# A change to a kernel

A Trainium2 kernel in raw Bass for eight cores. Each change is traced through the code before it is run; then its result is given, and at the end why.

## The inputs

From the reference program:

~~~python
D_MODEL = 2048
BATCH = 1
SEQ = 256
DEPTH = 1
D_MIX = D_MODEL
D_CONV = D_MIX // 2
CONV_GROUPS = 16
CONV_WIDTH = 3
D_MLSTM = D_MIX - D_CONV
MLSTM_HEADS = 4
MLSTM_HEAD_DIM = D_MLSTM // MLSTM_HEADS
MLSTM_CHUNK = 64
N_KEYS = 128
N_EXPERTS = N_KEYS * N_KEYS
PEER_HEADS = 8
PEER_TOPK = 16
D_KEY = 256
PEER_BLOCK = 128
EPS = 1e-6
D_IN_PROJ = 3 * D_CONV + 4 * D_MLSTM + 2 * MLSTM_HEADS
kernel_name = "hymba_conv_mlstm_peer_layer"
_drawn_inputs = setup_inputs
def setup_inputs(seed: int = 0) -> dict:
    key = jax.random.key(seed)
    ks = jax.random.split(key, 16)
    f32 = jnp.float32
    nrm = lambda k, shape, s: jax.random.normal(k, shape, f32) * s
    x = jax.random.normal(ks[0], (BATCH, SEQ, D_MODEL), f32)
    norm_mix_g = 1.0 + nrm(ks[1], (DEPTH, D_MODEL), 0.02)
    w_in = nrm(ks[2], (DEPTH, D_MODEL, D_IN_PROJ), D_MODEL ** -0.5)
    b_igate = nrm(ks[3], (DEPTH, MLSTM_HEADS), 0.1)
    b_fgate = jnp.linspace(3.0, 6.0, MLSTM_HEADS, dtype=f32)[None, :] + nrm(ks[4], (DEPTH, MLSTM_HEADS), 0.1)
    conv_w = nrm(ks[5], (DEPTH, CONV_WIDTH, D_CONV), CONV_WIDTH ** -0.5)
    mlstm_norm_g = 1.0 + nrm(ks[6], (DEPTH, D_MLSTM), 0.02)
    w_out = nrm(ks[7], (DEPTH, D_MIX, D_MODEL), D_MIX ** -0.5)
    norm_ffn_g = 1.0 + nrm(ks[8], (DEPTH, D_MODEL), 0.02)
    w_query = nrm(ks[9], (DEPTH, D_MODEL, PEER_HEADS * D_KEY), D_MODEL ** -0.5)
    sub_keys_1 = nrm(ks[10], (DEPTH, N_KEYS, D_KEY // 2), (D_KEY // 2) ** -0.5)
    sub_keys_2 = nrm(ks[11], (DEPTH, N_KEYS, D_KEY // 2), (D_KEY // 2) ** -0.5)
    expert_u = nrm(ks[12], (DEPTH, N_EXPERTS, D_MODEL), D_MODEL ** -0.5)
    expert_v = nrm(ks[13], (DEPTH, N_EXPERTS, D_MODEL), PEER_HEADS ** -0.5)
    norm_final_g = 1.0 + nrm(ks[14], (D_MODEL,), 0.02)
    return {"x": x, "norm_mix_g": norm_mix_g, "w_in": w_in, "b_igate": b_igate,
            "b_fgate": b_fgate, "conv_w": conv_w, "mlstm_norm_g": mlstm_norm_g,
            "w_out": w_out, "norm_ffn_g": norm_ffn_g, "w_query": w_query,
            "sub_keys_1": sub_keys_1, "sub_keys_2": sub_keys_2, "expert_u": expert_u,
            "expert_v": expert_v, "norm_final_g": norm_final_g}
def setup_inputs(seed=0):
    import zlib
    import numpy as np
    out = dict(_drawn_inputs(seed))
    spreads = {}
    factors = {'b_igate': 200.0, 'mlstm_norm_g': 11.384, 'norm_final_g': 21.516, 'norm_ffn_g': 11.915}
    for name, (base, spread) in spreads.items():
        noise = np.random.default_rng([zlib.crc32(name.encode()), seed]).standard_normal(out[name].shape)
        drawn = base * np.exp(spread * noise) if base else spread * noise
        out[name] = __import__('jax').numpy.asarray(drawn.astype(out[name].dtype))
    for name, factor in factors.items():
        out[name] = (out[name] * factor).astype(out[name].dtype)
    return out
~~~

## The kernel

This version passes the check below. Parts that the changes do not touch are left out, as marked.

~~~python
from contextlib import ExitStack
import concourse.bass as bass
from concourse import mybir
ALU = mybir.AluOpType
ACT = mybir.ActivationFunctionType
AX_X = mybir.AxisListType.X
F32 = mybir.dt.float32
U32 = mybir.dt.uint32
P = 128
CORES = 8
EPS = 1e-6
LOWEST = -3.4028234663852886e38
FAR = 1e30
EXP_FLOOR = -200.0
T, D = 256, 2048
OWN = T // CORES
C = D // P
UC = C // 2
NH, DH = 4, 256
DC, DM = 1024, 1024
NK, DK = 128, 128
PH, TOPK = 8, 16
HALF = TOPK // 2
BLOCK = D // 4
UW = 2048
MATRICES = (("q", 8), ("k", 8), ("cx", 8), ("cc", 8), ("v", 8), ("cb", 8), ("o", 8), ("out", 16),
            ("query0", 8), ("query1", 8))
FIRST = {}
WEIGHT_TILES = 0
# ... lines 30 to 32 left out
SLOTS = 16
SMALL = {}
SMALL_W = 0
# ... lines 36 to 39 left out
def hybrid_layer(nc, x, small, gains, weights, expert_u, expert_v, out):
    with ExitStack() as ctx:
        def sb(name, shape, dt=F32):
            return ctx.enter_context(nc.sbuf_tensor(name, shape, dt))
        def sem(name):
            return ctx.enter_context(nc.semaphore(name))
# ... lines 46 to 50 left out
        G = work[:, 0:D]
        GT = work[:, D:2 * D].rearrange("p (k m) -> p k m", m=P)
# ... lines 53 to 59 left out
        part = lambda name: smalls[:, SMALL[name]]
        same_token, iota16 = part("same_token"), place[:, 0:TOPK]
        g_mix, start, causal = part("g_mix"), part("start"), part("causal")
        taps = part("taps").rearrange("p (w m) -> p w m", w=3)
# ... lines 64 to 66 left out
        Z, E, LF, F_SUM, A, ONES, VALID = (rows[:, i, :] for i in range(7))
        SEEN_BIAS = rows[:, 3, :]
# ... lines 69 to 72 left out
        mixT = sb("mixT", [P, C, OWN])
        x1, xn2, u_nat = G[:, 0:BLOCK], G[:, BLOCK:2 * BLOCK], G[:, 3 * BLOCK:4 * BLOCK]
        xn2T = G[:, 2 * BLOCK:3 * BLOCK].rearrange("p (c m) -> p c m", m=P)
        mixer = work[:, D:2 * D].rearrange("p (i n) -> p i n", n=T)
        by_channel = lambda ap: ap.rearrange("p (m t) -> p m t", m=DC // P)
        uT = by_channel(work[:, D:D + 2 * T])
        conv_y, conv_t = by_channel(mixer[:, 2, :]), by_channel(mixer[:, 3, :])
        cb_sb, h_sb, sig_o = (mixer[:, i, :] for i in range(4, 7))
        stat = sb("stat", [P, 32])
        col = lambda i, n=1: stat[:, i:i + n]
        X_SQ, X_MS, X_ROOT, X_INV, X_TMP = (col(2 * i, 2) for i in range(5))
        M_MAX, F_OWN, M_T, LIMIT, NQ, DEN = (col(10 + i) for i in range(6))
        SQ, MS, ROOT, INV, TMP, WARM, EPS_COL = (col(16 + i) for i in range(7))
        area = x_nat[:, :, :].rearrange("p a d -> p (a d)")
        taken = [0]
        def after_window(words):
            taken[0] += words
            assert taken[0] <= 2 * D
            return area[:, taken[0] - words:taken[0]]
        pairs = lambda n: after_window(2 * n).rearrange("p (s n) -> p s n", s=2)
        scores, left = pairs(NK), pairs(T)
        cand = after_window(T)
        top_v, top_i, top_f = pairs(TOPK), pairs(TOPK).bitcast(U32), pairs(TOPK)
        best_v, best_i = after_window(TOPK), after_window(TOPK).bitcast(U32)
        half_i, half_f, found = pairs(TOPK).bitcast(U32), pairs(TOPK), pairs(TOPK)
        match = after_window(2 * TOPK * TOPK).rearrange("p (s k a) -> p s k a", s=2, a=TOPK)
        idx_f = after_window(TOPK)
        gate, dots, acts = pairs(TOPK), pairs(TOPK), pairs(TOPK)
        total = after_window(2)
        spread = after_window(2 * TOPK * OWN).rearrange("p (g k t) -> p g k t", g=2, t=OWN)
        idx, v_idx = sb("idx", [P, 2, TOPK], U32), sb("v_idx", [P, 2, TOPK], U32)
        unused = after_window(TOPK)
        products = [xnT[:, i * UC:(i + 1) * UC, :].rearrange("p k t -> p (k t)") for i in range(2)]
        ps = ctx.enter_context(nc.psum_tensor("ps", [P, 8, 512], F32))
        flat = ps[:, :, :].rearrange("p b n -> p (b n)")
        chunks = flat.rearrange("p (k t) -> p k t", t=T)
        x_rep = flat[:, 0:D]
        gathered = [sem(f"gathered{s}") for s in range(SLOTS)]
        landed = [sem(f"landed{s}") for s in range(SLOTS)]
        x_landed = [sem(f"x_landed{a}") for a in range(2)]
        small_landed, gains_landed, out_stored = sem("small_landed"), sem("gains_landed"), sem("out_stored")
        constants, own_taken, own_copied = sem("constants"), sem("own_taken"), sem("own_copied")
        gains_spread, gains_copied = sem("gains_spread"), sem("gains_copied")
        tile_used, dotted, summed = sem("tile_used"), sem("dotted"), sem("summed")
        dve_step, warm = sem("dve_step"), sem("warm")
        x_squared, x_mean, x_root, x_inv, xs_dve, xs_act = (
            sem("x_squared"), sem("x_mean"), sem("x_root"), sem("x_inv"), sem("xs_dve"), sem("xs_act"))
        x_turned, xnT_dve, xnT_act = sem("x_turned"), sem("xnT_dve"), sem("xnT_act")
        gate_w_ready, gates_done, gate_act, gate_dve = (
            sem("gate_w_ready"), sem("gates_done"), sem("gate_act"), sem("gate_dve"))
        q_copied, q_turned, qT_ready = sem("q_copied"), sem("q_turned"), sem("qT_ready")
        G_copied, G_turned, GT_ready, S_done, sw_ready, sw_turned, swT_ready = (
            sem("G_copied"), sem("G_turned"), sem("GT_ready"), sem("S_done"), sem("sw_ready"),
            sem("sw_turned"), sem("swT_ready"))
        sx_done, sxT_ready, h_ready, h_squared, h_mean, h_root = (
            sem("sx_done"), sem("sxT_ready"), sem("h_ready"), sem("h_squared"), sem("h_mean"),
            sem("h_root"))
        cx_copied, u_ready, u_turned, uT_ready = (
            sem("cx_copied"), sem("u_ready"), sem("u_turned"), sem("uT_ready"))
        cb_copied, cb_turned, conv_ready = (
            sem("cb_copied"), sem("cb_turned"), sem("conv_ready"))
        o_ready, ml_ready, ml_turned, mix_ready = (
            sem("o_ready"), sem("ml_ready"), sem("ml_turned"), sem("mix_ready"))
        x1_ready, squared, sum_done, root_done, xn2_ready, xn2_turned, xn2T_ready, rep_done = (
            sem("x1_ready"), sem("squared"), sem("sum_done"), sem("root_done"),
            sem("xn2_ready"), sem("xn2_turned"), sem("xn2T_ready"), sem("rep_done"))
        s_done, s_copied, soft_in, soft_out, idx_ready, acts_ready, v_idx_ready, spread_ready = (
            sem("s_done"), sem("s_copied"), sem("soft_in"), sem("soft_out"), sem("idx_ready"), sem("acts_ready"),
            sem("v_idx_ready"), sem("spread_ready"))
        out_ready = sem("out_ready")
        def slot(n):
            return n % SLOTS
        def wait_landed(eng, n):
            if n < WEIGHT_TILES:
                eng.wait_ge(landed[slot(n)], 16 * (n // SLOTS + 1))
            else:
                eng.wait_ge(gathered[slot(n)], 16 * ((n - WEIGHT_TILES) // SLOTS + 1))
        def u_tile(g, k):
            return WEIGHT_TILES + TOPK * g + k
        def v_tile(g, k):
            return u_tile(g, k) + 2 * TOPK
        def last_of(name):
            return FIRST[name] + dict(MATRICES)[name]
        def free_slot(eng, n):
            before = n - SLOTS
            if before < 0:
                return
            if before < WEIGHT_TILES:
                eng.wait_ge(tile_used, before + 1)
                return
            m = before - WEIGHT_TILES
            if m < 2 * TOPK:
                eng.wait_ge(dotted, m + 1)
            else:
                eng.wait_ge(summed, m - 2 * TOPK + 1)
        with nc.Block() as block:
            @block.sync
            def _(sp):
                for a in range(2):
                    sp.dma_start(x_nat[:, a, :], x[a * P:(a + 1) * P, :]).then_inc(x_landed[a], 16)
                for n in range(WEIGHT_TILES):
                    free_slot(sp, n)
                    sp.dma_start(ring[:, slot(n), :], weights[n]).then_inc(landed[slot(n)], 16)
                sp.wait_ge(out_ready, 1)
                sp.dma_start(out, x1).then_inc(out_stored, 16)
                sp.wait_ge(out_stored, 16)
            @block.gpsimd
            def _(pool):
                pool.memset(ident, 0.0).then_inc(constants, 1)
                pool.iota(place[:, :], [[1, T]], base=0, channel_multiplier=0,
                          allow_small_or_imprecise_dtypes=True).then_inc(constants, 1)
                pool.wait_ge(constants, 2)
                pool.affine_select(out=ident, in_=ident, compare_op=ALU.not_equal, fill=1.0, base=0,
                                   pattern=[[-1, P]], channel_multiplier=1).then_inc(constants, 1)
                pool.wait_ge(small_landed, 16)
                for g in range(2):
                    src = part("gate_w").rearrange("p (k n) -> p k n", k=C)[:, :, g * NH:(g + 1) * NH]
                    nc.gpsimd.tensor_copy(gate_w[:, g, :, :].rearrange("p k (h t) -> p k h t", h=NH),
                                          src.unsqueeze(3).broadcast_to([P, C, NH, OWN])).then_inc(gate_w_ready, 1)
                for g in range(2):
                    for k in range(TOPK):
                        if k % HALF == 0:
                            pool.wait_ge(idx_ready, 2 * g + k // HALF + 1)
                        n = u_tile(g, k)
                        free_slot(pool, n)
                        pool.indirect_dma_start(
                            ring[:, slot(n), :], None, expert_u,
                            bass.IndirectOffsetOnAxis(ap=idx[:, g, k:k + 1], axis=0))\
                            .then_inc(gathered[slot(n)], 16)
                for g in range(2):
                    pool.wait_ge(v_idx_ready, g + 1)
                    for k in range(TOPK):
                        n = v_tile(g, k)
                        free_slot(pool, n)
                        pool.indirect_dma_start(
                            ring[:, slot(n), :], None, expert_v,
                            bass.IndirectOffsetOnAxis(ap=v_idx[:, g, k:k + 1], axis=0),
                            bounds_check=NK * NK - 1, oob_is_err=False).then_inc(gathered[slot(n)], 16)
            @block.tensor
            def _(pe):
                def weight_tile(n):
                    wait_landed(pe, n)
                    return ring[:, slot(n), :]
                def project(name, lhs, groups, bank):
                    rows_of, width = P // groups, 1024 // groups
                    for i in range(8):
                        w = weight_tile(FIRST[name] + i)
                        for kk in range(2):
                            k = 2 * i + kk
                            for g in range(groups):
                                last = nc.tensor.matmul(
                                    ps[g * rows_of:(g + 1) * rows_of, bank, 0:width], lhs(k, g),
                                    w[:, kk * 1024 + g * width:kk * 1024 + (g + 1) * width],
                                    start=k == 0, stop=k == C - 1)
                        last.then_inc(tile_used, 1)
                own = lambda k, g: xnT[:, k, T - OWN:T]
                own_and_before = lambda k, g: xnT[:, k, T - 64:T]
                pe.wait_ge(constants, 3)
                pe.wait_ge(x_landed[1], 16)
                for b in range(4):
                    last = nc.tensor.matmul(ps[b * OWN:(b + 1) * OWN, 7, :], ident[:, P - OWN:P],
                                            x_nat[:, 1, b * BLOCK:(b + 1) * BLOCK], start=True, stop=True)
                last.then_inc(own_taken, 1)
                pe.wait_ge(xs_dve, 1)
                pe.wait_ge(xs_act, 1)
                pe.wait_ge(own_copied, 1)
                for k in range(C):
                    for a in range(2):
                        last = nc.tensor.transpose(chunks[:, k, a * P:(a + 1) * P], x_nat[:, a, k * P:(k + 1) * P], ident)
                    if k % 2 == 1:
                        last.then_inc(x_turned, 1)
                pe.wait_ge(gate_w_ready, 2)
                for g in range(2):
                    for k in range(C):
                        if g == 0 and k % 2 == 0:
                            pe.wait_ge((xnT_dve, xnT_act)[k // 2 % 2], k // 4 * 2 + 2)
                        last = nc.tensor.matmul(ps[:, 0, g * T:(g + 1) * T], gate_w[:, g, k, :], xnT[:, k, :],
                                                start=k == 0, stop=k == C - 1)
                    last.then_inc(gates_done, 1)
                pe.wait_ge(gains_landed, 16)
                for i in range(2):
                    last = nc.tensor.matmul(ps[:, 2 + i, :], gain_rows[:, 2 * BLOCK:], gain_rows[:, i * BLOCK:(i + 1) * BLOCK],
                                            start=True, stop=True)
                last.then_inc(gains_spread, 1)
                project("q", own, NH, 1)
                pe.wait_ge(q_copied, 1)
                for c in range(2):
                    last = nc.tensor.transpose(ps[:, 1, T + c * P:T + (c + 1) * P], q_sb[:, c * P:(c + 1) * P], ident)
                last.then_inc(q_turned, 1)
                def turn_G(j):
                    pe.wait_ge(G_copied, j + 1)
                    if j >= 2:
                        pe.wait_ge(GT_ready, j - 1)
                    for c in range(4):
                        last = nc.tensor.transpose(ps[:, 2 + j % 2, c * P:(c + 1) * P],
                                                   G[:, j * BLOCK + c * P:j * BLOCK + (c + 1) * P], ident)
                    last.then_inc(G_turned, 1)
                pe.wait_ge(qT_ready, 1)
                pe.wait_ge(gains_copied, 2)
                for j in range(4):
                    for c in range(2):
# ... lines 274 to 282 left out
                for k in range(C):
                    if k % 4 == 0:
                        pe.wait_ge(GT_ready, k // 4 + 1)
                    last = nc.tensor.matmul(ps[:, 1, 0:T], GT[:, k, :], xnT[:, k, :], start=k == 0, stop=k == C - 1)
                last.then_inc(S_done, 1)
                project("cx", own_and_before, 2, 2)
                project("cc", own_and_before, 2, 3)
                pe.wait_ge(sw_ready, 1)
                for a in range(2):
                    last = nc.tensor.transpose(ps[:, 1, T + a * P:T + (a + 1) * P], sw[:, a * P:(a + 1) * P], ident)
                last.then_inc(sw_turned, 1)
                pe.wait_ge(swT_ready, 1)
                for k in range(C):
                    for a in range(2):
                        last = nc.tensor.matmul(ps[:, 4 + k // 4, k % 4 * P:(k % 4 + 1) * P],
                                                x_nat[:, a, k * P:(k + 1) * P], swT[:, a, :],
                                                start=a == 0, stop=a == 1)
                    if k % 4 == 3:
                        last.then_inc(sx_done, 1)
                pe.wait_ge(u_ready, 1)
                for c in range(4):
                    last = nc.tensor.transpose(ps[:, 2, c * P:(c + 1) * P], u_nat[:, c * P:(c + 1) * P], ident)
                last.then_inc(u_turned, 1)
                pe.wait_ge(sxT_ready, 4)
                project("v", lambda k, h: sxT[:, k, h * OWN:(h + 1) * OWN], NH, 0)
                project("cb", own, NH, 1)
                project("o", own, NH, 3)
                pe.wait_ge(cb_copied, 1)
                for c in range(2):
                    last = nc.tensor.transpose(ps[:, 1, T + c * P:T + (c + 1) * P], cb_sb[:, c * P:(c + 1) * P], ident)
                last.then_inc(cb_turned, 1)
                pe.wait_ge(conv_ready, 1)
                for k in range(C):
                    if k == C // 2:
                        pe.wait_ge(ml_ready, 1)
                        for c in range(2):
                            last = nc.tensor.transpose(ps[:, 3, T + c * P:T + (c + 1) * P],
                                                       sig_o[:, c * P:(c + 1) * P], ident)
                        last.then_inc(ml_turned, 1)
                        pe.wait_ge(mix_ready, 1)
                    w = weight_tile(FIRST["out"] + k)
                    for b in range(4):
                        last = nc.tensor.matmul(ps[b * OWN:(b + 1) * OWN, 4, :], mixT[:, k, :],
                                                w[:, b * BLOCK:(b + 1) * BLOCK], start=k == 0, stop=k == C - 1)
                    last.then_inc(tile_used, 1)
                def sum_blocks(r):
                    pe.wait_ge(squared, r + 1)
                    nc.tensor.matmul(ps[:, 5, 0:1], same_token, SQ, start=True, stop=True).then_inc(sum_done, 1)
                sum_blocks(0)
                pe.wait_ge(xn2_ready, 1)
                for c in range(4):
                    last = nc.tensor.transpose(ps[:, 6, c * P:(c + 1) * P], xn2[:, c * P:(c + 1) * P], ident)
                last.then_inc(xn2_turned, 1)
                for b in range(4):
                    last = nc.tensor.matmul(ps[:, b, :], same_token[b * OWN:(b + 1) * OWN, :],
                                            xn2[b * OWN:(b + 1) * OWN, :], start=True, stop=True)
                last.then_inc(rep_done, 1)
                pe.wait_ge(xn2T_ready, 1)
                for g in range(2):
                    project(f"query{g}", lambda k, h: xn2T[:, k % 4, k // 4 * OWN:(k // 4 + 1) * OWN], NH, 4 + g)
                    pe.wait_ge(q_copied, g + 2)
                    for c in range(2):
                        last = nc.tensor.transpose(ps[:, 4 + g, T + c * P:T + (c + 1) * P],
                                                   q_sb[:, c * P:(c + 1) * P], ident)
                    last.then_inc(q_turned, 1)
                    pe.wait_ge(qT_ready, g + 2)
                    for s in range(2):
                        last = nc.tensor.matmul(ps[:, 7 - g, s * NK:(s + 1) * NK], qT[:, s, :], keys[:, s, :],
                                                start=True, stop=True)
                    last.then_inc(s_done, 1)
                nc.tensor.matmul(ps[:, 4, :], ident, x1, start=True, stop=False, skip_group_check=True)
                for g in range(2):
                    pe.wait_ge(spread_ready, g + 1)
                    for k in range(TOPK):
                        v = weight_tile(v_tile(g, k))
                        for b in range(4):
                            last = nc.tensor.matmul(ps[b * OWN:(b + 1) * OWN, 4, :], spread[:, g, k, :],
                                                    v[:, b * BLOCK:(b + 1) * BLOCK], start=False,
                                                    stop=g == 1 and k == TOPK - 1, skip_group_check=True)
                        last.then_inc(summed, 1)
                sum_blocks(1)
            @block.scalar
            def _(act):
                act.dma_start(smalls[:, :], small).then_inc(small_landed, 16)
                act.dma_start(gain_rows, gains).then_inc(gains_landed, 16)
                act.wait_ge(warm, 1)
                nc.scalar.activation(WARM, WARM, ACT.Sqrt).then_inc(warm, 1)
                for a in range(2):
                    act.wait_ge(x_landed[a], 16)
                    nc.scalar.activation(xnT[:, a * UC:(a + 1) * UC, :].rearrange("p k t -> p (k t)"), x_nat[:, a, :], ACT.Square,
                                         accum_out=X_SQ[:, a:a + 1]).then_inc(x_squared, 1)
                act.wait_ge(x_mean, 1)
                nc.scalar.activation(X_ROOT, X_MS, ACT.Sqrt).then_inc(x_root, 1)
                act.wait_ge(x_inv, 1)
                act.wait_ge(own_taken, 1)
                nc.scalar.activation(x_nat[:, 1, :], x_nat[:, 1, :], ACT.Copy, scale=X_INV[:, 1:2]).then_inc(xs_act, 1)
                act.wait_ge(small_landed, 16)
                for k in range(C):
                    if k // 2 % 2 == 1:
                        act.wait_ge(x_turned, k // 2 + 1)
                        nc.scalar.activation(xnT[:, k, :], chunks[:, k, :], ACT.Copy, scale=g_mix[:, k:k + 1])\
                            .then_inc(xnT_act, 1)
                act.wait_ge(gate_dve, 1)
                nc.scalar.activation(E, E, ACT.Exp, scale=-1.0).then_inc(gate_act, 1)
                act.wait_ge(gate_dve, 2)
                nc.scalar.activation(E, E, ACT.Ln).then_inc(gate_act, 1)
                act.wait_ge(gate_dve, 3)
                nc.scalar.activation(LIMIT, M_T, ACT.Exp, scale=-1.0).then_inc(gate_act, 1)
                nc.scalar.activation(E, A, ACT.Exp).then_inc(gate_act, 1)
                act.wait_ge(gains_spread, 1)
# ... lines 393 to 396 left out
                for j in range(4):
                    act.wait_ge(tile_used, FIRST["k"] + 2 * (j + 1))
                    nc.scalar.activation(G[:, j * BLOCK:(j + 1) * BLOCK], ps[:, 4 + j, :], ACT.Copy, scale=DH ** -0.5)\
                        .then_inc(G_copied, 1)
                act.wait_ge(sw_turned, 1)
# ... lines 402 to 407 left out
                                     ps[:, 2, :].rearrange("p (c b t) -> p c b t", c=4, b=2), ACT.Copy)\
                    .then_inc(uT_ready, 1)
                act.wait_ge(h_ready, 1)
                nc.scalar.activation(q_sb[:, :], h_sb, ACT.Square, accum_out=SQ).then_inc(h_squared, 1)
                act.wait_ge(h_mean, 1)
                nc.scalar.activation(ROOT, MS, ACT.Sqrt).then_inc(h_root, 1)
                act.wait_ge(tile_used, last_of("cb"))
                nc.scalar.activation(cb_sb, ps[:, 1, 0:T], ACT.Copy).then_inc(cb_copied, 1)
                act.wait_ge(tile_used, last_of("o"))
                nc.scalar.activation(sig_o, ps[:, 3, 0:DH], ACT.Sigmoid).then_inc(o_ready, 1)
                act.wait_ge(o_ready, 1)
                nc.scalar.activation(WARM, WARM, ACT.Sqrt)
                def root_of_mean(r):
                    act.wait_ge(sum_done, r + 1)
                    nc.scalar.activation(ROOT, ps[:, 5, 0:1], ACT.Sqrt, scale=1.0 / D, bias=EPS_COL).then_inc(root_done, 1)
                act.wait_ge(x1_ready, 1)
                nc.scalar.activation(xn2, x1, ACT.Square, accum_out=SQ).then_inc(squared, 1)
                root_of_mean(0)
                for g in range(2):
                    act.wait_ge(tile_used, last_of(f"query{g}"))
                    nc.scalar.activation(q_sb[:, :], ps[:, 4 + g, 0:T], ACT.Copy).then_inc(q_copied, 1)
                    act.wait_ge(s_done, g + 1)
                    nc.scalar.activation(scores[:, :, :].rearrange("p s n -> p (s n)"), ps[:, 7 - g, 0:2 * NK], ACT.Copy)\
                        .then_inc(s_copied, 1)
                    act.wait_ge(soft_in, g + 1)
                    nc.scalar.activation(gate[:, g, :], gate[:, g, :], ACT.Exp).then_inc(soft_out, 1)
                for g in range(2):
                    act.wait_ge(dotted, TOPK * (g + 1))
                    nc.scalar.activation(acts[:, g, :], dots[:, g, :], ACT.Gelu).then_inc(acts_ready, 1)
                nc.scalar.activation(WARM, WARM, ACT.Sqrt)
                act.wait_ge(summed, 2 * TOPK)
                nc.scalar.activation(xn2, ps[:, 4, :], ACT.Square, accum_out=SQ).then_inc(squared, 1)
                root_of_mean(1)
            @block.vector
            def _(dve):
                steps = [0]
                def chain(ins):
                    steps[0] += 1
                    ins.then_inc(dve_step, 1)
                    dve.wait_ge(dve_step, steps[0])
                def inverse_root(ms, root, inv, tmp):
                    chain(nc.vector.reciprocal(inv, root))
                    chain(nc.vector.scalar_tensor_tensor(out=tmp, in0=inv, scalar=-0.5, in1=inv, op0=ALU.mult, op1=ALU.mult))
                    chain(nc.vector.tensor_tensor(tmp, tmp, ms, ALU.mult))
                    chain(nc.vector.scalar_tensor_tensor(out=inv, in0=tmp, scalar=1.5, in1=inv, op0=ALU.add, op1=ALU.mult))
                nc.vector.memset(WARM, 1.0).then_inc(warm, 1)
                nc.vector.memset(EPS_COL, EPS)
                chain(nc.vector.memset(ONES, 1.0))
                dve.wait_ge(own_taken, 1)
                nc.vector.tensor_copy(x_own[:, :], ps[:, 7, :]).then_inc(own_copied, 1)
                dve.wait_ge(x_squared, 2)
                nc.vector.tensor_scalar(X_MS, X_SQ, 1.0 / D, EPS, ALU.mult, ALU.add).then_inc(x_mean, 1)
                dve.wait_ge(x_mean, 1)
                dve.wait_ge(x_root, 1)
# ... lines 462 to 475 left out
                dve.wait_ge(gates_done, 2)
                chain(nc.vector.tensor_scalar(Z, ps[:, 0, T:2 * T], part("b_f"), None, ALU.add))
                nc.vector.scalar_tensor_tensor(out=E, in0=Z, scalar=-1.0, in1=Z, op0=ALU.mult, op1=ALU.max)\
                    .then_inc(gate_dve, 1)
                chain(nc.vector.scalar_tensor_tensor(out=A, in0=ps[:, 0, 0:T], scalar=part("b_i"), in1=SEEN_BIAS,
                                                     op0=ALU.add, op1=ALU.add))
                dve.wait_ge(gate_act, 1)
                nc.vector.tensor_scalar(E, E, 1.0, None, ALU.add).then_inc(gate_dve, 1)
                dve.wait_ge(gate_act, 2)
                chain(nc.vector.scalar_tensor_tensor(out=LF, in0=Z, scalar=0.0, in1=E, op0=ALU.min, op1=ALU.subtract))
# ... lines 486 to 503 left out
                dve.wait_ge(sw_ready, 1)
                chain(nc.vector.tensor_reduce(NQ, sw[:, :], AX_X, ALU.add))
                chain(nc.vector.scalar_tensor_tensor(out=DEN, in0=NQ, scalar=-1.0, in1=NQ, op0=ALU.mult, op1=ALU.max))
                chain(nc.vector.tensor_tensor(DEN, DEN, LIMIT, ALU.max))
# ... lines 508 to 516 left out
                def tap(w, dst):
                    return nc.vector.tensor_tensor(dst, uT[:, :, 30 + w:30 + w + OWN],
                                                   taps[:, w, :].unsqueeze(2).broadcast_to([P, 8, OWN]), ALU.mult)
                dve.wait_ge(uT_ready, 1)
                chain(tap(0, conv_y))
                for w in (1, 2):
                    chain(tap(w, conv_t))
                    chain(nc.vector.tensor_tensor(conv_y, conv_y, conv_t, ALU.add))
                dve.wait_ge(tile_used, last_of("v"))
                nc.vector.tensor_scalar(h_sb, ps[:, 0, 0:DH], DEN, None, ALU.mult).then_inc(h_ready, 1)
                dve.wait_ge(h_squared, 1)
                nc.vector.tensor_scalar(MS, SQ, 1.0 / DH, EPS, ALU.mult, ALU.add).then_inc(h_mean, 1)
                dve.wait_ge(h_mean, 1)
                dve.wait_ge(h_root, 1)
                inverse_root(MS, ROOT, INV, TMP)
                dve.wait_ge(cb_turned, 1)
                nc.vector.tensor_tensor(mixT[:, 0:8, :].rearrange("p (g c) t -> p g c t", c=2),
                                        ps[:, 1, T:2 * T].rearrange("p (c g t) -> p g c t", c=2, g=NH),
                                        conv_y.rearrange("p (g c) t -> p g c t", c=2), ALU.mult)\
                    .then_inc(conv_ready, 1)
                dve.wait_ge(o_ready, 1)
                nc.vector.scalar_tensor_tensor(out=sig_o, in0=h_sb, scalar=INV, in1=sig_o,
                                               op0=ALU.mult, op1=ALU.mult).then_inc(ml_ready, 1)
                dve.wait_ge(ml_turned, 1)
                nc.vector.tensor_tensor(mixT[:, 8:16, :].rearrange("p (h c) t -> p c h t", c=2),
                                        ps[:, 3, T:2 * T].rearrange("p (c h t) -> p c h t", c=2, h=NH),
                                        g_ml.unsqueeze(3).broadcast_to([P, 2, NH, OWN]), ALU.mult).then_inc(mix_ready, 1)
                def inverse_root_of_mean(r):
                    dve.wait_ge(root_done, r + 1)
                    chain(nc.vector.tensor_scalar(MS, ps[:, 5, 0:1], 1.0 / D, EPS, ALU.mult, ALU.add))
                    chain(nc.vector.reciprocal(INV, ROOT))
                    chain(nc.vector.scalar_tensor_tensor(out=TMP, in0=INV, scalar=MS, in1=INV, op0=ALU.mult, op1=ALU.mult))
                    chain(nc.vector.tensor_scalar(TMP, TMP, -0.5, 1.5, ALU.mult, ALU.add))
                dve.wait_ge(tile_used, last_of("out"))
                nc.vector.tensor_tensor(x1, ps[:, 4, :], x_own[:, :], ALU.add).then_inc(x1_ready, 1)
                dve.wait_ge(squared, 1)
                dve.wait_ge(gains_copied, 2)
                chain(nc.vector.tensor_tensor(xn2, x1, g_ffn[:, :], ALU.mult))
                inverse_root_of_mean(0)
                nc.vector.tensor_scalar(xn2, xn2, INV, TMP, ALU.mult, ALU.mult).then_inc(xn2_ready, 1)
                dve.wait_ge(xn2_turned, 1)
                nc.vector.tensor_copy(xn2T[:, :, :].rearrange("p c m -> p (c m)"), ps[:, 6, :]).then_inc(xn2T_ready, 1)
                def top8(groups):
                    for src, values, places, _ in groups:
                        last = nc.vector.max(values[:, 0:HALF], src)
                    chain(last)
                    for src, values, places, _ in groups:
                        last = nc.vector.max_index(places[:, 0:HALF], values[:, 0:HALF], src)
                    return last
                def next8(groups):
                    for src, values, _, spare in groups:
                        last = nc.vector.match_replace(spare, values[:, 0:HALF], src, LOWEST)
                    chain(last)
                    for _, values, _, spare in groups:
                        last = nc.vector.max(values[:, HALF:], spare)
                    chain(last)
                    for _, values, places, spare in groups:
                        last = nc.vector.max_index(places[:, HALF:], values[:, HALF:], spare)
                    return last
                def experts_of(g, i):
                    ks = slice(i * HALF, (i + 1) * HALF)
                    spots = [P, 2, HALF, TOPK]
                    nc.vector.tensor_scalar(half_i[:, 0, ks], best_i[:, ks], 4, None, ALU.logical_shift_right)
                    chain(nc.vector.tensor_scalar(half_i[:, 1, ks], best_i[:, ks], 15, None, ALU.bitwise_and))
# ... lines 581 to 583 left out
                    chain(nc.vector.tensor_tensor(match[:, :, ks, :], match[:, :, ks, :],
                                                  top_f.unsqueeze(2).broadcast_to(spots), ALU.mult))
                    chain(nc.vector.tensor_reduce(found[:, :, ks], match[:, :, ks, :], AX_X, ALU.add))
                    chain(nc.vector.scalar_tensor_tensor(out=idx_f[:, ks], in0=found[:, 0, ks], scalar=float(NK),
                                                         in1=found[:, 1, ks], op0=ALU.mult, op1=ALU.add))
                    nc.vector.tensor_copy(idx[:, g, ks], idx_f[:, ks]).then_inc(idx_ready, 1)
                def query_turned(g):
                    dve.wait_ge(q_turned, g + 2)
                    nc.vector.tensor_copy(qT[:, :, :].rearrange("p c m -> p (c m)"), ps[:, 4 + g, T:2 * T])\
                        .then_inc(qT_ready, 1)
                def choose(g):
# ... lines 595 to 609 left out
                    dve.wait_ge(soft_out, g + 1)
                    chain(nc.vector.tensor_reduce(total[:, g:g + 1], gate[:, g, :], AX_X, ALU.add))
                    chain(nc.vector.reciprocal(total[:, g:g + 1], total[:, g:g + 1]))
                    chain(nc.vector.tensor_scalar(gate[:, g, :], gate[:, g, :], total[:, g:g + 1], None, ALU.mult))
                def dot(g, k):
                    n = u_tile(g, k)
                    done = TOPK * g + k
                    if done >= 2:
                        dve.wait_ge(dotted, done - 1)
                    wait_landed(dve, n)
                    u = ring[:, slot(n), :]
                    nc.vector.scalar_tensor_tensor(out=products[k % 2], in0=u, scalar=1.0, in1=x_rep, op0=ALU.mult, op1=ALU.mult,
                                                   accum_out=dots[:, g, k:k + 1]).then_inc(dotted, 1)
                def weigh(g):
                    dve.wait_ge(acts_ready, g + 1)
                    chain(nc.vector.tensor_tensor(acts[:, g, :], acts[:, g, :], gate[:, g, :], ALU.mult))
                    chain(nc.vector.tensor_scalar(unused, acts[:, g, :], 0.0, float(NK * NK), ALU.is_equal, ALU.mult))
                    nc.vector.tensor_tensor(v_idx[:, g, :], unused, idx[:, g, :], ALU.add).then_inc(v_idx_ready, 1)
                    nc.vector.tensor_tensor(spread[:, g, :, :], acts[:, g, :].unsqueeze(2).broadcast_to([P, TOPK, OWN]),
                                            same_token[:, 0:OWN].unsqueeze(1).broadcast_to([P, TOPK, OWN]), ALU.mult)\
                        .then_inc(spread_ready, 1)
                query_turned(0)
                choose(0)
                query_turned(1)
                choose(1)
                dve.wait_ge(rep_done, 1)
                for g in range(2):
                    for k in range(TOPK):
                        dot(g, k)
                    weigh(g)
                dve.wait_ge(squared, 2)
                chain(nc.vector.tensor_tensor(x1, ps[:, 4, :], g_final[:, :], ALU.mult))
                inverse_root_of_mean(1)
                nc.vector.tensor_scalar(x1, x1, INV, TMP, ALU.mult, ALU.mult).then_inc(out_ready, 1)
def build_program():
    nc = bass.Bass("TRN2", target_bir_lowering=False)
    dram = lambda name, shape, kind="ExternalInput": nc.dram_tensor(name, shape, F32, kind=kind).ap()
    hybrid_layer(nc, dram("x_window", (T, D)), dram("small", (P, SMALL_W)), dram("gains", (4, 2 * BLOCK + P)),
                 dram("weights", (WEIGHT_TILES, P, UW)), dram("expert_u", (NK * NK, D)), dram("expert_v", (NK * NK, D)),
                 dram("out", (P, BLOCK), "ExternalOutput"))
    return nc
def kernel(x, norm_mix_g, w_in, b_igate, b_fgate, conv_w, mlstm_norm_g, w_out, norm_ffn_g, w_query, sub_keys_1,
           sub_keys_2, expert_u, expert_v, norm_final_g):
    import numpy as np
    from concourse.bass_utils import run_bass_kernel_spmd
    arr = lambda a: np.asarray(a)
    x, w_in, w_out, w_query = arr(x)[0], arr(w_in)[0], arr(w_out)[0], arr(w_query)[0]
    def two_chunks(w):
        return w.reshape(8, 2, P, 1024).transpose(0, 2, 1, 3).reshape(8, P, UW)
# ... lines 659 to 668 left out
    shared = {
        "g_mix": chunk_cols(arr(norm_mix_g)[0]),
        "gate_w": w_in[:, -2 * NH:].reshape(C, P, 2 * NH).transpose(1, 0, 2).reshape(P, -1),
        "b_i": by_head(arr(b_igate)[0]), "b_f": by_head(arr(b_fgate)[0]),
        "same_token": (token[:, None] == token[None, :]).astype(np.float32),
        "taps": arr(conv_w)[0].reshape(3, DC // P, P).transpose(2, 0, 1).reshape(P, -1),
        "g_ml": arr(mlstm_norm_g)[0].reshape(NH, 2, P).transpose(2, 1, 0).reshape(P, -1),
# ... lines 676 to 692 left out
~~~

## The check

Each version is built for the chip and then run in the instruction-level simulator with its race detector on. The run must end, and the outputs must be finite and agree with the reference within bounds. A version can fail by a data race, a semaphore race, a deadlock, NaN or inf, wrong values, a read of memory that it has not written, or a refusal by the build. The simulator fills memory that was never written with NaN and refuses most reads of bytes that still belong to an earlier tile.

## Change 1, to the kernel above

~~~diff
--- before.py
+++ after.py
@@ -83,6 +83,7 @@
         X_SQ, X_MS, X_ROOT, X_INV, X_TMP = (col(2 * i, 2) for i in range(5))
         M_MAX, F_OWN, M_T, LIMIT, NQ, DEN = (col(10 + i) for i in range(6))
         SQ, MS, ROOT, INV, TMP, WARM, EPS_COL = (col(16 + i) for i in range(7))
+        SQ_LATE = col(24)
         area = x_nat[:, :, :].rearrange("p a d -> p (a d)")
         taken = [0]
         def after_window(words):
@@ -111,6 +112,7 @@
         landed = [sem(f"landed{s}") for s in range(SLOTS)]
         x_landed = [sem(f"x_landed{a}") for a in range(2)]
         small_landed, gains_landed, out_stored = sem("small_landed"), sem("gains_landed"), sem("out_stored")
+        rest_stored = sem("rest_stored")
         constants, own_taken, own_copied = sem("constants"), sem("own_taken"), sem("own_copied")
         gains_spread, gains_copied = sem("gains_spread"), sem("gains_copied")
         tile_used, dotted, summed = sem("tile_used"), sem("dotted"), sem("summed")
@@ -139,7 +141,8 @@
         s_done, s_copied, soft_in, soft_out, idx_ready, acts_ready, v_idx_ready, spread_ready = (
             sem("s_done"), sem("s_copied"), sem("soft_in"), sem("soft_out"), sem("idx_ready"), sem("acts_ready"),
             sem("v_idx_ready"), sem("spread_ready"))
-        out_ready = sem("out_ready")
+        y_squared, y_sum_done, y_root_done, out_ready = (
+            sem("y_squared"), sem("y_sum_done"), sem("y_root_done"), sem("out_ready"))
         def slot(n):
             return n % SLOTS
         def wait_landed(eng, n):
@@ -174,8 +177,9 @@
                     free_slot(sp, n)
                     sp.dma_start(ring[:, slot(n), :], weights[n]).then_inc(landed[slot(n)], 16)
                 sp.wait_ge(out_ready, 1)
-                sp.dma_start(out, x1).then_inc(out_stored, 16)
+                sp.dma_start(out[:, 0:T], x1[:, 0:T]).then_inc(out_stored, 16)
                 sp.wait_ge(out_stored, 16)
+                sp.wait_ge(rest_stored, 16)
             @block.gpsimd
             def _(pool):
                 pool.memset(ident, 0.0).then_inc(constants, 1)
@@ -325,10 +329,8 @@
                         last = nc.tensor.matmul(ps[b * OWN:(b + 1) * OWN, 4, :], mixT[:, k, :],
                                                 w[:, b * BLOCK:(b + 1) * BLOCK], start=k == 0, stop=k == C - 1)
                     last.then_inc(tile_used, 1)
-                def sum_blocks(r):
-                    pe.wait_ge(squared, r + 1)
-                    nc.tensor.matmul(ps[:, 5, 0:1], same_token, SQ, start=True, stop=True).then_inc(sum_done, 1)
-                sum_blocks(0)
+                pe.wait_ge(squared, 1)
+                nc.tensor.matmul(ps[:, 5, 0:1], same_token, SQ, start=True, stop=True).then_inc(sum_done, 1)
                 pe.wait_ge(xn2_ready, 1)
                 for c in range(4):
                     last = nc.tensor.transpose(ps[:, 6, c * P:(c + 1) * P], xn2[:, c * P:(c + 1) * P], ident)
@@ -360,7 +362,9 @@
                                                     v[:, b * BLOCK:(b + 1) * BLOCK], start=False,
                                                     stop=g == 1 and k == TOPK - 1, skip_group_check=True)
                         last.then_inc(summed, 1)
-                sum_blocks(1)
+                pe.wait_ge(y_squared, 2)
+                nc.tensor.matmul(ps[:, 5, 0:1], same_token, SQ_LATE, start=True, stop=False)
+                nc.tensor.matmul(ps[:, 5, 0:1], same_token, SQ, start=False, stop=True).then_inc(y_sum_done, 1)
             @block.scalar
             def _(act):
                 act.dma_start(smalls[:, :], small).then_inc(small_landed, 16)
@@ -417,12 +421,10 @@
                 nc.scalar.activation(sig_o, ps[:, 3, 0:DH], ACT.Sigmoid).then_inc(o_ready, 1)
                 act.wait_ge(o_ready, 1)
                 nc.scalar.activation(WARM, WARM, ACT.Sqrt)
-                def root_of_mean(r):
-                    act.wait_ge(sum_done, r + 1)
-                    nc.scalar.activation(ROOT, ps[:, 5, 0:1], ACT.Sqrt, scale=1.0 / D, bias=EPS_COL).then_inc(root_done, 1)
                 act.wait_ge(x1_ready, 1)
                 nc.scalar.activation(xn2, x1, ACT.Square, accum_out=SQ).then_inc(squared, 1)
-                root_of_mean(0)
+                act.wait_ge(sum_done, 1)
+                nc.scalar.activation(ROOT, ps[:, 5, 0:1], ACT.Sqrt, scale=1.0 / D, bias=EPS_COL).then_inc(root_done, 1)
                 for g in range(2):
                     act.wait_ge(tile_used, last_of(f"query{g}"))
                     nc.scalar.activation(q_sb[:, :], ps[:, 4 + g, 0:T], ACT.Copy).then_inc(q_copied, 1)
@@ -436,8 +438,11 @@
                     nc.scalar.activation(acts[:, g, :], dots[:, g, :], ACT.Gelu).then_inc(acts_ready, 1)
                 nc.scalar.activation(WARM, WARM, ACT.Sqrt)
                 act.wait_ge(summed, 2 * TOPK)
-                nc.scalar.activation(xn2, ps[:, 4, :], ACT.Square, accum_out=SQ).then_inc(squared, 1)
-                root_of_mean(1)
+                nc.scalar.activation(xn2[:, 0:T], ps[:, 4, 0:T], ACT.Square, accum_out=SQ).then_inc(y_squared, 1)
+                act.wait_ge(y_sum_done, 1)
+                nc.scalar.activation(ROOT, ps[:, 5, 0:1], ACT.Sqrt, scale=1.0 / D, bias=EPS_COL).then_inc(y_root_done, 1)
+                act.wait_ge(out_ready, 2)
+                act.dma_start(out[:, T:], x1[:, T:]).then_inc(rest_stored, 16)
             @block.vector
             def _(dve):
                 steps = [0]
@@ -541,9 +546,10 @@
                 nc.vector.tensor_tensor(mixT[:, 8:16, :].rearrange("p (h c) t -> p c h t", c=2),
                                         ps[:, 3, T:2 * T].rearrange("p (c h t) -> p c h t", c=2, h=NH),
                                         g_ml.unsqueeze(3).broadcast_to([P, 2, NH, OWN]), ALU.mult).then_inc(mix_ready, 1)
-                def inverse_root_of_mean(r):
-                    dve.wait_ge(root_done, r + 1)
+                def inverse_root_of_mean(summed_up, rooted):
+                    dve.wait_ge(summed_up, 1)
                     chain(nc.vector.tensor_scalar(MS, ps[:, 5, 0:1], 1.0 / D, EPS, ALU.mult, ALU.add))
+                    dve.wait_ge(rooted, 1)
                     chain(nc.vector.reciprocal(INV, ROOT))
                     chain(nc.vector.scalar_tensor_tensor(out=TMP, in0=INV, scalar=MS, in1=INV, op0=ALU.mult, op1=ALU.mult))
                     chain(nc.vector.tensor_scalar(TMP, TMP, -0.5, 1.5, ALU.mult, ALU.add))
@@ -552,7 +558,7 @@
                 dve.wait_ge(squared, 1)
                 dve.wait_ge(gains_copied, 2)
                 chain(nc.vector.tensor_tensor(xn2, x1, g_ffn[:, :], ALU.mult))
-                inverse_root_of_mean(0)
+                inverse_root_of_mean(sum_done, root_done)
                 nc.vector.tensor_scalar(xn2, xn2, INV, TMP, ALU.mult, ALU.mult).then_inc(xn2_ready, 1)
                 dve.wait_ge(xn2_turned, 1)
                 nc.vector.tensor_copy(xn2T[:, :, :].rearrange("p c m -> p (c m)"), ps[:, 6, :]).then_inc(xn2T_ready, 1)
@@ -637,10 +643,13 @@
                     for k in range(TOPK):
                         dot(g, k)
                     weigh(g)
-                dve.wait_ge(squared, 2)
+                dve.wait_ge(summed, 2 * TOPK)
+                nc.vector.scalar_tensor_tensor(out=xn2[:, T:], in0=ps[:, 4, T:], scalar=1.0, in1=ps[:, 4, T:], op0=ALU.mult,
+                                               op1=ALU.mult, accum_out=SQ_LATE).then_inc(y_squared, 1)
                 chain(nc.vector.tensor_tensor(x1, ps[:, 4, :], g_final[:, :], ALU.mult))
-                inverse_root_of_mean(1)
-                nc.vector.tensor_scalar(x1, x1, INV, TMP, ALU.mult, ALU.mult).then_inc(out_ready, 1)
+                inverse_root_of_mean(y_sum_done, y_root_done)
+                for half in (slice(0, T), slice(T, 2 * T)):
+                    nc.vector.tensor_scalar(x1[:, half], x1[:, half], INV, TMP, ALU.mult, ALU.mult).then_inc(out_ready, 1)
 def build_program():
     nc = bass.Bass("TRN2", target_bir_lowering=False)
     dram = lambda name, shape, kind="ExternalInput": nc.dram_tensor(name, shape, F32, kind=kind).ap()
~~~

### Trace

1. The diff, hunk by hunk.
 - `SQ_LATE = col(24)`: a new one-word column of `stat` (SBUF, 32 columns).
 - `rest_stored`, `y_squared`, `y_sum_done`, `y_root_done`: new semaphores.
 - sync: the store becomes `out[:, 0:T]` from `x1[:, 0:T]`, and `rest_stored` is waited for too.
 - tensor: `sum_blocks` goes. The first sum is inlined on `squared` 1. The last is two matmuls into `ps[:, 5, 0:1]`, from `SQ_LATE` then `SQ`, after `y_squared` 2.
 - scalar: `root_of_mean` is inlined, and the late square covers only `ps[:, 4, 0:T]`. The root then runs on `y_sum_done`, and ACT issues the second store after `out_ready` 2.
 - vector: `inverse_root_of_mean` takes two semaphores and reads `ps[:, 5, 0:1]` before waiting for the root. A new square reads `ps[:, 4, T:]`. The final scale is in two halves.

2. Columns. `X_SQ` to `X_TMP` take 0 to 9, `M_MAX` to `DEN` take 10 to 15, and `SQ` to `EPS_COL` take 16 to 22. Column 24 is free and in range. `SQ_LATE` is written by `accum_out=SQ_LATE` before the matmul that reads it, since that matmul sits behind `y_squared` 2.

3. Can `y_squared` reach 2 with one half missing? ACT gives one increment and DVE gives one, and nothing else touches it. The value 2 therefore needs both. The increments are unordered, but no wait asks for 1, so no wait can be met by the wrong one.

4. The two-matmul sum. The first has `start=True, stop=False`, the second `start=False, stop=True`, both on bank 5, column 0. The Trainium skill's PSUM page says the first flag clears the bank's bits and a later matmul without it adds where the bit is set. The result is `SQ_LATE + SQ`, summed over partitions of one token. Earlier contents of bank 5 (query 1 in 0:T, its transpose in T:2T) have been read: DVE takes qT from it before `qT_ready` 3, which PE waits for. This is closed by `pe.wait_ge(qT_ready, g + 2)`.

5. First use of the changed root. PE increments `sum_done`; ACT then reads `ps[:, 5, 0:1]` for `ROOT`, and DVE, released by `dve.wait_ge(summed_up, 1)`, reads the same word for `MS`. Formerly DVE waited for `root_done`, which ordered it after ACT. Now nothing orders these two reads. They touch the same bank and quadrants on two engines. The PSUM page counts ScalarE-read with VectorE-read on one bank × quadrant as a collision on silicon. By bytes both are reads, so data order is intact. Whether the detector reports read against read is not settled by the printed code.
 PE's later overwrite of bank 5 is safe: it is behind `xn2T_ready`, which DVE gives after `rooted` and its own MS read.

6. Last use, the same pair. After `y_sum_done` ACT roots and DVE reads for `MS`, again unordered. `ROOT` is read only after `y_root_done` 1, so its value is the new one; `MS` is written and chained.

7. The late squares. Both engines wait for `summed` 32, the last PE increment. ACT reads `ps[:, 4, 0:T]` into `xn2[:, 0:T]`; DVE reads `ps[:, 4, T:]` into `xn2[:, T:]`. The SBUF halves are disjoint. The accumulators are different columns. Bank 4 is 512 words in one bank, so both halves lie in bank 4, all four quadrants, with no order between ACT and DVE. Disjoint columns do not exempt a collision under the PSUM page. DVE's next `x1` product reads all of bank 4, possibly beside ACT as well; the removed `dve.wait_ge(squared, 2)` used to order that.

8. Operands of the new DVE instruction: `in0=ps[:, 4, T:], scalar=1.0, in1=ps[:, 4, T:]`. Both tensor inputs are in PSUM. Does any rule allow this? The same PSUM page says a VectorE instruction may take at most one tensor input from PSUM, and that the second is read as zeros without an error on the chip. The exceptions are pointer scalars and the match-value pairs; this is neither. The identical address does not make it one operand: the instruction has two tensor patterns.
 Other printed DVE instructions each have one PSUM tensor: `ps[:, 4, :]` with `x_own`, `ps[:, 1, T:2 * T]` with `conv_y`, `ps[:, 0, 0:T]` with `SEEN_BIAS`. The new line is the only one with two, so nothing printed shows that a build accepts it.
 Followed on: if the build checks operands against this rule, the kernel is refused before any instruction runs. If it does not and the second operand is zeros, `SQ_LATE` is 0. The final mean square then lacks half the columns of each of the four blocks, `INV` is about 1.4 times too large, and the output is wrong throughout.

9. Buffer reuse around the tail. `xn2` was last read by PE (`rep_done`), which DVE awaited and which precedes `summed` in PE order. `x1` is overwritten by DVE after `summed` 32; PE's `ident, x1` matmul precedes those. `SQ`'s earlier reader is the first sum matmul, and ACT passed `sum_done` 1. All are closed.

10. The output. DVE writes half 0:T, then T:2T; `INV` and `TMP` are chained before. `out_ready` rises to 1 then 2 from one engine, which the page describes as a strict FIFO. SP waits for 1 and stores 0:T; ACT waits for 2 and stores T:. The regions in SBUF and DRAM are disjoint. SP waits for both store semaphores at 16, each with a single DMA.
 Deadlock: PE waits for y_squared, which needs only `summed`; ACT and DVE then wait for PE; ACT's `out_ready` wait comes after its root. There is no cycle.

11. Weighing. Ordering by semaphores, buffer reuse and counts close. Two faults remain. One is an instruction with two PSUM tensor inputs, present on every schedule and visible at build time. The other is unordered ACT and DVE access to banks 4 and 5, met only when running. If the rule on PSUM inputs is enforced at the build, refusal comes first. The Trainium skill does not say that the builder enforces it, so a bank conflict, wrong values or a lenient pass stay possible. The forecast is a refusal by the build at the new `scalar_tensor_tensor`.

Verdict before the run: the build refuses it (chance of passing: 27 in 100).

### Result

The version was refused by the build.

~~~text
AssertionError: scalar_tensor_tensor: in0 and in1 cannot both be in PSUM; an instruction reads at most one non-scalar input from PSUM (copy one to SBUF first)
  line 698, in kernel: r = run_bass_kernel_spmd(build_program(), in_maps, core_ids=list(range(CORES)))
  line 656, in build_program: hybrid_layer(nc, dram("x_window", (T, D)), dram("small", (P, SMALL_W)), dram("gains", (4, 2 * BLOCK + P)),
  line 446, in hybrid_layer: @block.vector
  line 647, in _: nc.vector.scalar_tensor_tensor(out=xn2[:, T:], in0=ps[:, 4, T:], scalar=1.0, in1=ps[:, 4, T:], op0=ALU.mult,
~~~

## Trying a fix

Step 8 found it: the message's `in0` and `in1` are `ps[:, 4, T:]` twice, at line 647. One must come from SBUF. Copying into `xn2[:, T:]` supplies it; ordering the ACT and DVE reads also closes the bank conflicts of steps 5 to 7.

~~~diff
--- before.py
+++ after.py
@@ -363,5 +363,5 @@
                                                     stop=g == 1 and k == TOPK - 1, skip_group_check=True)
                         last.then_inc(summed, 1)
-                pe.wait_ge(y_squared, 2)
+                pe.wait_ge(y_squared, 3)
                 nc.tensor.matmul(ps[:, 5, 0:1], same_token, SQ_LATE, start=True, stop=False)
                 nc.tensor.matmul(ps[:, 5, 0:1], same_token, SQ, start=False, stop=True).then_inc(y_sum_done, 1)
@@ -438,5 +438,5 @@
                     nc.scalar.activation(acts[:, g, :], dots[:, g, :], ACT.Gelu).then_inc(acts_ready, 1)
                 nc.scalar.activation(WARM, WARM, ACT.Sqrt)
-                act.wait_ge(summed, 2 * TOPK)
+                act.wait_ge(y_squared, 1)
                 nc.scalar.activation(xn2[:, 0:T], ps[:, 4, 0:T], ACT.Square, accum_out=SQ).then_inc(y_squared, 1)
                 act.wait_ge(y_sum_done, 1)
@@ -549,6 +549,6 @@
                 def inverse_root_of_mean(summed_up, rooted):
                     dve.wait_ge(summed_up, 1)
+                    dve.wait_ge(rooted, 1)
                     chain(nc.vector.tensor_scalar(MS, ps[:, 5, 0:1], 1.0 / D, EPS, ALU.mult, ALU.add))
-                    dve.wait_ge(rooted, 1)
                     chain(nc.vector.reciprocal(INV, ROOT))
                     chain(nc.vector.scalar_tensor_tensor(out=TMP, in0=INV, scalar=MS, in1=INV, op0=ALU.mult, op1=ALU.mult))
@@ -645,6 +645,9 @@
                     weigh(g)
                 dve.wait_ge(summed, 2 * TOPK)
-                nc.vector.scalar_tensor_tensor(out=xn2[:, T:], in0=ps[:, 4, T:], scalar=1.0, in1=ps[:, 4, T:], op0=ALU.mult,
+                nc.vector.tensor_copy(xn2[:, T:], ps[:, 4, T:]).then_inc(y_squared, 1)
+                dve.wait_ge(y_squared, 1)
+                nc.vector.scalar_tensor_tensor(out=xn2[:, T:], in0=xn2[:, T:], scalar=1.0, in1=xn2[:, T:], op0=ALU.mult,
                                                op1=ALU.mult, accum_out=SQ_LATE).then_inc(y_squared, 1)
+                dve.wait_ge(y_squared, 3)
                 chain(nc.vector.tensor_tensor(x1, ps[:, 4, :], g_final[:, :], ALU.mult))
                 inverse_root_of_mean(y_sum_done, y_root_done)
~~~

Both tensor inputs now lie in SBUF, so the refusal goes. `y_squared` totals 3: the copy, then one square from each engine. Both later increments follow the copy's, so waits for 1 are sound. ACT reads bank 4 after the copy, and the `g_final` product waits for both squares. `MS` again follows `ROOT`. The new risk is the in-place square or a fault hidden by the early refusal; neither seems likely. Chance of passing: 90 in 100.

The patched version passed the check.

The pass confirms that the build accepts the square once both of its inputs are read from the SBUF copy in `xn2[:, T:]`, and that the count of 3 and the later `MS` read are sound in the check; the patched version was not run on a chip. It cures the fault and keeps the split square. It gives up the early `MS` read, and the `g_final` product now waits for both squares. No run tested that added order alone, so its need in the simulator is not proven.

## Why change 1 failed

The deciding rule is that one VectorE instruction may take at most one tensor input from PSUM, as the Trainium skill's PSUM page gives it; naming the same bytes twice still makes two inputs.

Before the change ACT squared the whole of `ps[:, 4, :]` through a single input with `accum_out=SQ`, so the pair never arose.

On a chip. The build refuses this version, so no program exists and nothing reaches a chip.

The trace in hindsight. The forecast was right, and step 8 decided it, by the real cause.

One wording is false. Step 8, "Other printed DVE instructions each have one PSUM tensor": they have at most one, and many, such as the reciprocal in `inverse_root`, have none.

Step 11 left open whether the builder enforces the rule; the refusal settles that it does.

The unordered ACT and DVE reads of banks 4 and 5, from steps 5 to 7, are ordered in the patched version. Whether the detector would have reported them was never run.

To carry over. For every new or changed VectorE instruction, as when work moves from ScalarE, count the tensor inputs that lie in PSUM: squaring by passing one PSUM slice as both `in0` and `in1` makes two, and the build allows one.
